# Pool mixer reworked: meta-token tail packed into four 32-partition groups, normalization folded into the band matrices, and work before the pooled matmuls reordered

A Trainium2 kernel in Tile, reviewed for correctness before it was run.

## The reference

~~~python
import math
import jax, jax.numpy as jnp
from jax import lax
import numpy as np
D_MODEL = 1024
BATCH = 1
SEQ = 256
DEPTH = 2
N_META = 16
N_MIXERS = 2
POOL_WINDOWS = (2, 4, 8, 16)
N_POOL_GROUPS = len(POOL_WINDOWS)
POOL_GROUP = D_MODEL // N_POOL_GROUPS
DIFF_HEAD_DIM = 64
DIFF_HEADS = D_MODEL // (2 * DIFF_HEAD_DIM)
D_FF = 256 * ((8 * D_MODEL // 3 + 255) // 256)
Q_BLOCK = 128
EPS = 1e-6
N_POOL_LAYERS = (DEPTH + 1) // 2
N_ATTN_LAYERS = DEPTH // 2
kernel_name = 'hybrid_pool_diffattn_macaron'
def rmsnorm(x, g):
    xf = x.astype(jnp.float32)
    y = xf * lax.rsqrt(jnp.mean(xf * xf, axis=-1, keepdims=True) + EPS)
    return (y * g.astype(jnp.float32)).astype(x.dtype)
def swiglu(h, w1, w3, w2):
    return (jax.nn.silu(h @ w1) * (h @ w3)) @ w2
def lambda_init_fn(layer_idx):
    return 0.8 - 0.6 * math.exp(-0.3 * layer_idx)
def causal_multiscale_pool(h, w, b, scale):
    bsz, L, D = h.shape
    hf = h.astype(jnp.float32)
    cs = jnp.pad(jnp.cumsum(hf, axis=1), ((0, 0), (1, 0), (0, 0)))
    hg = hf.reshape(bsz, L, N_POOL_GROUPS, POOL_GROUP)
    csg = cs.reshape(bsz, L + 1, N_POOL_GROUPS, POOL_GROUP)
    t = jnp.arange(L)
    pooled = []
    for g, win in enumerate(POOL_WINDOWS):
        lo = jnp.maximum(t + 1 - win, 0)
        cnt = (t + 1 - lo).astype(jnp.float32)
        pooled.append((csg[:, 1:, g] - csg[:, lo, g]) / cnt[None, :, None])
    pooled = jnp.stack(pooled, axis=2)
    diff = (pooled - hg).astype(h.dtype)
    y = jnp.einsum('blgc,gcd->blgd', diff, w) + b
    return y.reshape(bsz, L, D) * scale
def diff_attention(h, w_qkv, w_o, lq1, lk1, lq2, lk2, subln_g, lambda_init):
    bsz, L, D = h.shape
    H, d = DIFF_HEADS, DIFF_HEAD_DIM
    q, k, v = jnp.split(h @ w_qkv, 3, axis=-1)
    q = q.reshape(bsz, L, H, 2, d)
    k = k.reshape(bsz, L, H, 2, d)
    v = v.reshape(bsz, L, H, 2 * d)
    lam = (jnp.exp(jnp.sum(lq1.astype(jnp.float32) * lk1.astype(jnp.float32)))
           - jnp.exp(jnp.sum(lq2.astype(jnp.float32) * lk2.astype(jnp.float32)))
           + lambda_init)
    n_blk = -(-L // Q_BLOCK)
    Lp = n_blk * Q_BLOCK
    qb = jnp.pad(q, ((0, 0), (0, Lp - L), (0, 0), (0, 0), (0, 0)))
    qb = qb.reshape(bsz, n_blk, Q_BLOCK, H, 2, d).transpose(1, 0, 2, 3, 4, 5)
    key_pos = jnp.arange(L)
    neg = jnp.finfo(jnp.float32).min
    def block(args):
        qi, i = args
        s = jnp.einsum('bqhcd,bkhcd->bhcqk', qi, k).astype(jnp.float32) * (d ** -0.5)
        qpos = i * Q_BLOCK + jnp.arange(Q_BLOCK)
        mask = key_pos[None, :] <= qpos[:, None]
        p = jax.nn.softmax(jnp.where(mask, s, neg), axis=-1)
        a = p[:, :, 0] - lam * p[:, :, 1]
        return jnp.einsum('bhqk,bkhe->bqhe', a.astype(v.dtype), v)
    o = lax.map(block, (qb, jnp.arange(n_blk)))
    o = o.transpose(1, 0, 2, 3, 4).reshape(bsz, Lp, H, 2 * d)[:, :L]
    o = rmsnorm(o, subln_g) * (1.0 - lambda_init)
    return o.reshape(bsz, L, H * 2 * d) @ w_o
def setup_inputs(seed: int = 0) -> dict:
    key = jax.random.key(seed)
    ks = jax.random.split(key, 20)
    f32 = jnp.float32
    nrm = lambda k, s, sc: jax.random.normal(k, s, f32) * sc
    gain = lambda k, s: 1.0 + 0.02 * jax.random.normal(k, s, f32)
    NP, NA = N_POOL_LAYERS, N_ATTN_LAYERS
    return {
        'x': jax.random.normal(ks[0], (BATCH, SEQ, D_MODEL), f32),
        'meta_tokens': nrm(ks[1], (N_META, D_MODEL), 1.0),
        'ffn_norm_pre': gain(ks[2], (DEPTH, 2, D_MODEL)),
        'ffn_norm_post': gain(ks[3], (DEPTH, 2, D_MODEL)),
        'ffn_w1': nrm(ks[4], (DEPTH, 2, D_MODEL, D_FF), D_MODEL ** -0.5),
        'ffn_w3': nrm(ks[5], (DEPTH, 2, D_MODEL, D_FF), D_MODEL ** -0.5),
        'ffn_w2': nrm(ks[6], (DEPTH, 2, D_FF, D_MODEL), D_FF ** -0.5),
        'mix_norm_pre': gain(ks[7], (DEPTH, D_MODEL)),
        'mix_norm_post': gain(ks[8], (DEPTH, D_MODEL)),
        'pool_w': nrm(ks[9], (NP, N_POOL_GROUPS, POOL_GROUP, POOL_GROUP), POOL_GROUP ** -0.5),
        'pool_b': nrm(ks[10], (NP, N_POOL_GROUPS, POOL_GROUP), 0.01),
        'pool_scale': 1.0 + 0.1 * jax.random.normal(ks[11], (NP, D_MODEL), f32),
        'attn_w_qkv': nrm(ks[12], (NA, D_MODEL, 3 * D_MODEL), D_MODEL ** -0.5),
        'attn_w_o': nrm(ks[13], (NA, D_MODEL, D_MODEL), D_MODEL ** -0.5),
        'attn_lambda_q1': nrm(ks[14], (NA, DIFF_HEAD_DIM), 0.1),
        'attn_lambda_k1': nrm(ks[15], (NA, DIFF_HEAD_DIM), 0.1),
        'attn_lambda_q2': nrm(ks[16], (NA, DIFF_HEAD_DIM), 0.1),
        'attn_lambda_k2': nrm(ks[17], (NA, DIFF_HEAD_DIM), 0.1),
        'attn_subln': gain(ks[18], (NA, 2 * DIFF_HEAD_DIM)),
    }
def reference(x, meta_tokens, ffn_norm_pre, ffn_norm_post, ffn_w1, ffn_w3, ffn_w2,
              mix_norm_pre, mix_norm_post, pool_w, pool_b, pool_scale,
              attn_w_qkv, attn_w_o, attn_lambda_q1, attn_lambda_k1, attn_lambda_q2,
              attn_lambda_k2, attn_subln):
    bsz = x.shape[0]
    meta = jnp.broadcast_to(meta_tokens[None].astype(x.dtype), (bsz, N_META, x.shape[-1]))
    h = jnp.concatenate([meta, x], axis=1)
    for i in range(DEPTH):
        f = swiglu(rmsnorm(h, ffn_norm_pre[i, 0]), ffn_w1[i, 0], ffn_w3[i, 0], ffn_w2[i, 0])
        h = h + 0.5 * rmsnorm(f, ffn_norm_post[i, 0])
        hn = rmsnorm(h, mix_norm_pre[i])
        j = i // N_MIXERS
        if i % N_MIXERS == 0:
            m = causal_multiscale_pool(hn, pool_w[j], pool_b[j], pool_scale[j])
        else:
            m = diff_attention(hn, attn_w_qkv[j], attn_w_o[j], attn_lambda_q1[j],
                               attn_lambda_k1[j], attn_lambda_q2[j], attn_lambda_k2[j],
                               attn_subln[j], lambda_init_fn(i))
        h = h + rmsnorm(m, mix_norm_post[i])
        f = swiglu(rmsnorm(h, ffn_norm_pre[i, 1]), ffn_w1[i, 1], ffn_w3[i, 1], ffn_w2[i, 1])
        h = h + 0.5 * rmsnorm(f, ffn_norm_post[i, 1])
    return h[:, N_META:]
_drawn_inputs = setup_inputs
def setup_inputs(seed=0):
    import zlib
    import numpy as np
    out = dict(_drawn_inputs(seed))
    spreads = {}
    factors = {'ffn_norm_post': 3.119,
     'attn_lambda_q1': 200.0,
     'attn_subln': 200.0,
     'mix_norm_pre': 3.01,
     'mix_norm_post': 3.499}
    for name, (base, spread) in spreads.items():
        noise = np.random.default_rng([zlib.crc32(name.encode()), seed]).standard_normal(out[name].shape)
        drawn = base * np.exp(spread * noise) if base else spread * noise
        out[name] = __import__('jax').numpy.asarray(drawn.astype(out[name].dtype))
    for name, factor in factors.items():
        out[name] = (out[name] * factor).astype(out[name].dtype)
    return out
~~~

## The kernel before

This version passed the check below.

Parts that the change does not touch are left out, as marked.

~~~python
import math
from contextlib import ExitStack
import concourse.bass as bass
import concourse.tile as tile
from concourse import mybir
from concourse._compat import with_exitstack
from concourse.masks import make_identity
F32 = mybir.dt.float32
F32R = mybir.dt.float32r
AF = mybir.ActivationFunctionType
ALU = mybir.AluOpType
ENG = mybir.EngineType
PSUM = bass.MemoryType.PSUM
P = 128
D = 1024
NK = D // P
NMETA = 16
SEQ = 256
L = NMETA + SEQ
FF = 2816
NB = FF // P
H = 8
HD = 64
EPS = 1e-6
WINDOWS = (2, 4, 8, 16)
NEG = -3.0e38
LAMBDA_INIT = 0.8 - 0.6 * math.exp(-0.3)
UNIT = 1024
W2_CUT = (8, 7, 7)
RAW_BUFS = 6
WT_BUFS = 8
SLACK = 1
BETWEEN = 1
LAST_REFILL = (1, 0)
OUT_FIRST = 2
OUT_REFILL = (1, 1, 1, 1, 1)
OUT_HELD = 5
OUT_TABLE = 2
OUT_VECTOR = (2, 3)
EXACT = {L: 0, SEQ: 1}
FIRST_UNITS = 6
WARM_START = 8
UPLACE = 1
YORDER = (2, 0, 1, 3)
RMS_REFILL = (1, 1, 1)
SUM_REFILL = 0
LATE = 2
POOL_H = ((0, 1), (1, 2), (2, 4), (4, 6), (6, 8))
POOL_SQ = ((0, 2), (2, 4), (4, 6), (6, 8))
AHEAD = (0, 3, 4, 4, 4)
O1 = (0, 1, 2, 3, 4, 5, 6, 7)
O3 = (3, 4, 0, 5, 1, 6, 2, 7)
OA = (4, 5, 0, 6, 1, 7, 2, 3)
ORDER = (O1, O3, OA, OA, OA)
WARM0 = 12
WARM2 = 3
EARLY = (0, 3, 4)
BESIDE = (1, 2, 5)
REFILL = (0, 0, 0, 0, 0, 0, 0, 2)
C_FPRE, C_FPOST, C_MPRE, C_MPOST, C_PB, C_PS, C_SUB, C_META = 0, 32, 64, 80, 96, 104, 112, 113
C_ALL = 120
class Weights:
    def __init__(self, nc, raw_pool, pool, units):
        self.nc, self.raw_pool, self.pool, self.units = nc, raw_pool, pool, units
        self.raws, self.parts, self.firsts = {}, {}, {}
        self.loaded = self.highs = self.done = self.used = self.made = self.taken = 0
    def _load(self):
# ... lines 68 to 70 left out
        self.raws[u] = self.raw_pool.tile([P, UNIT], F32, tag="raw", name="raw")
        self.nc.sync.dma_start(out=self.raws[u][:, :n], in_=src)
        self.loaded += 1
    def _first(self, k):
        cuts = sorted({6 * k, 6 * k + 6, 8 * ((6 * k + 5) // 8)} | ({3} if k == 0 else set()))
        cuts = [c for c in cuts if 6 * k <= c <= 6 * k + 6]
        return [(a // 8, slice(a % 8 * P, a % 8 * P + (b - a) * P)) for a, b in zip(cuts, cuts[1:])]
    def first_load(self, k, engines):
        for (u, at), engine in zip(self._first(k), engines):
            if u not in self.raws:
                self.raws[u] = self.raw_pool.tile([P, UNIT], F32, tag="raw", name="raw")
                self.loaded += 1
            engine.dma_start(out=self.raws[u][:, at], in_=self.units[u][0][:, at])
    def first_high(self, k):
        for u, at in self._first(k):
            if u == self.highs:
                hi = self.pool.tile([P, UNIT], F32R, tag="whi", name="whi", bufs=WT_BUFS + 1)
                self.parts[u] = self.firsts[u] = [hi, self.pool.tile([P, UNIT], F32R, tag="wlo", name="wlo")]
                self.highs += 1
            copy = self.nc.vector.tensor_copy if at.start == k == 0 else self.nc.scalar.copy
            copy(self.firsts[u][0][:, at], self.raws[u][:, at])
    def first_low(self, k):
        for u, at in self._first(k):
# ... lines 94 to 103 left out
    def _high(self):
# ... lines 105 to 110 left out
        hi = self.pool.tile([P, UNIT], F32R, tag="whi", name="whi", bufs=WT_BUFS + 1)
        self.nc.scalar.copy(out=hi[:, :n], in_=self.raws[u][:, :n])
        self.parts[u] = [hi, None]
    def split(self, count=1):
        while count and self.done < len(self.units):
# ... lines 116 to 120 left out
            lo = self.pool.tile([P, UNIT], F32R, tag="wlo", name="wlo")
# ... lines 122 to 124 left out
            self.made += 1
            count -= 1
            self.load_ahead()
    def take(self):
# ... lines 129 to 136 left out
class Banks:
    def __init__(self, pools):
        self.pools, self.at = pools, 0
    def __call__(self):
        self.at += 1
        return self.pools[(self.at - 1) % len(self.pools)].tile([P, 512], F32, tag="bank", name="bank")
@with_exitstack
def trunk(ctx, tc, ht, w13a, w13b, w2t, w2n, wqkva, wqkv, wo, wp, lamv, mask, band, gpost, out):
    nc = tc.nc
    ctx.enter_context(tc.manual_schedule(engines={ENG.PE, ENG.Activation, ENG.DVE, ENG.SP}))
    const = ctx.enter_context(tc.tile_pool(name="const", bufs=1))
    act = ctx.enter_context(tc.tile_pool(name="act", bufs=1))
    raw_pool = ctx.enter_context(tc.tile_pool(name="raw", bufs=RAW_BUFS))
    wt = ctx.enter_context(tc.tile_pool(name="wt", bufs=WT_BUFS))
    tmp = ctx.enter_context(tc.tile_pool(name="tmp", bufs=2))
    units = []
    early = ExitStack()
    bands = early.enter_context(tc.tile_pool(name="bands", bufs=1, side="right")).tile([P, 4, 176], F32, name="bands")
    wps = []
    def up_units(i, b):
        return [(w13b[i, b - 3, c], 1024) for c in range(2)]
# ... lines 158 to 178 left out
    hv = act.tile([P, C_ALL + NK * L], F32, name="h")
    vt = hv[:, 0:C_ALL]
    hall = hv[:, C_ALL:].rearrange("p (a b) -> p a b", b=L)
    h = [hall[:, j, :] for j in range(NK)]
    btall = act.tile([P, NK, L], F32, name="bt")
    for j in range(NK):
        at = slice(C_ALL + j * L if j else 0, C_ALL + (j + 1) * L)
        nc.sync.dma_start(out=hv[:, at], in_=ht[:, at])
        w.first_load(j, (nc.sync, nc.sync) if j else (nc.scalar, nc.sync))
    ones = const.tile([P, P], F32, name="ones")
    nc.gpsimd.memset(ones, -0.5 / D)
    ones_r = const.tile([P, P], F32R, name="ones_r")
    nc.vector.tensor_copy(ones_r, ones)
    ones_e = const.tile([P, P], F32, name="ones_e")
    nc.gpsimd.memset(ones_e, -0.5 / P)
    eps_c = const.tile([P, 1], F32, name="eps_c")
    nc.gpsimd.memset(eps_c, EPS)
    zero_c = const.tile([P, 1], F32, name="zero_c")
    nc.gpsimd.memset(zero_c, 0.0)
    ident = const.tile([P, P], F32, name="ident")
    make_identity(nc, ident)
    dummy = const.tile([P, 1], F32, name="dummy")
    nc.scalar.activation(out=dummy, in_=eps_c, func=AF.Abs_reciprocal_sqrt)
    half = const.tile([P, 32], F32, name="half")
    pbs = const.tile([P, NK], F32, name="pbs")
    psg = const.tile([P, NK], F32, name="psg")
    subg = const.tile([P, 1], F32, name="subg")
    pfirst = const.tile([P, 2 * NK], F32, name="pfirst")
    pbg = const.tile([P, NK], F32, name="pbg")
# ... lines 208 to 213 left out
    def xcol(x, lo, hi):
        return x[0][:, lo:hi], x[1][:, lo:hi]
    def warm(bank, operand, count, n=256):
        idle = bank()
        for _ in range(count):
            nc.tensor.matmul(idle[:, :n], lhsT=operand[:, 0:P], rhs=operand[:, 0:n], start=True, stop=True)
    def newton(out, y, s, n, off):
        t = tmp.tile([P, L], F32, tag="nt", name="nt", bufs=1)[:, :n]
# ... lines 222 to 224 left out
    def rsqrt_table(s, n, eps, tag, width=L):
        y = tmp.tile([P, width], F32, tag=f"ny{tag}", name="ny", bufs=1)[:, :n]
        nc.scalar.activation(out=y, in_=s, func=AF.Abs_reciprocal_sqrt, scale=-2.0, bias=eps_c if eps else zero_c)
        return y
    def rsqrt(s, n, eps, tag, width=L, ahead=None):
        y = rsqrt_table(s, n, eps, tag, width)
        if ahead is not None:
            table(ahead, y[:, 0:1])
        newton(y, y, s, n, -0.5 * EPS if eps else 0.0)
        return y
    def table(func, src):
        nc.scalar.activation(out=dummy, in_=src, func=func)
    class Residual:
# ... lines 238 to 244 left out
        def begin(self):
            n = self.n
            for j, (a, b) in enumerate(self.post.ab):
                t = tmp.tile([P, L], F32, tag="rt", name="rt")
# ... lines 249 to 256 left out
        def refine(self):
            n, post = self.n, self.post
            post.begin_refine()
            t = tmp.tile([P, L], F32, tag="rt", name="rt")
# ... lines 261 to 264 left out
        def part(self, j, low):
            if self.pairs:
                return self.pairs[j][:, low * self.n:(low + 1) * self.n]
            return act.tile([P, L], F32R, tag=f"x{'lo' if low else 'hi'}{j}", name="x")
        def product(self, j):
            n = self.n
            t = tmp.tile([P, L], F32, tag="rt", name="rt")
            nc.vector.tensor_tensor(t[:, :n], self.post.bt[j][:, :n], self.post.r[:, :n], ALU.mult)
            self.t = t
        def tile(self, j, after=None):
# ... lines 275 to 285 left out
            sq = tmp.tile([P, L], F32, tag="rsq", name="rsq", bufs=3)
# ... lines 287 to 297 left out
        def flush(self):
# ... lines 299 to 302 left out
            acc = tmp.tile([P, L], F32, tag="acc", name="acc")
            nc.vector.tensor_tensor(acc[:, :n], self.acc[:, :n], sq[:, :n], ALU.add)
            self.acc = acc
    class Start(Residual):
        def begin(self):
            pass
        def tile(self, j, after=None):
            hi = act.tile([P, L], F32R, tag=f"xhi{j}", name="xhi")
            lo = act.tile([P, L], F32R, tag=f"xlo{j}", name="xlo")
# ... lines 312 to 316 left out
            sq = tmp.tile([P, L], F32, tag="rsq", name="rsq", bufs=3)
# ... lines 318 to 323 left out
    class Post:
        def __init__(self, n, gains, next_gain, ahead):
            self.n, self.gains, self.next, self.ahead, self.acc = n, gains, next_gain, ahead, None
            self.r = None
# ... lines 328 to 331 left out
        def first(self, j, beside=False):
# ... lines 333 to 336 left out
            b = act.tile([P, L], F32, tag=f"xhi{j}", name="b")
# ... lines 338 to 342 left out
        def old(self, j, beside=False):
            n, g = self.n, vt[:, self.next + j:self.next + j + 1]
            a = act.tile([P, L], F32, tag=f"xlo{j}", name="a")
# ... lines 346 to 350 left out
        def new(self, j, y, gain, bias):
            b = act.tile([P, L], F32, tag=f"xhi{j}", name="b")
# ... lines 353 to 365 left out
        def squared(self, j, y, scale=1.0, bias=0.0, add=True):
            n = self.n
            sq = tmp.tile([P, L], F32, tag="sq", name="sq", bufs=3)
# ... lines 369 to 372 left out
        def add(self, j):
# ... lines 374 to 376 left out
            else:
                acc = tmp.tile([P, L], F32, tag="pacc", name="pacc")
# ... lines 379 to 388 left out
        def near_square(self, j, y):
            sq = tmp.tile([P, L], F32R, tag="rsq", name="sqr", bufs=3)
# ... lines 391 to 406 left out
        def begin_refine(self):
            self.c = tmp.tile([P, L], F32, tag="nt", name="nt", bufs=1)[:, :self.n]
# ... lines 409 to 411 left out
        def finish(self):
            self.r = tmp.tile([P, L], F32, tag="r1", name="r1", bufs=1)
            nc.vector.scalar_tensor_tensor(self.r[:, :self.n], self.c, 1.5, self.y, ALU.add, ALU.mult)
    def first_blocks(res, us, spans, sums, refill, order):
# ... lines 416 to 426 left out
        res.begin()
        ahead = sum(x is not None for x in res.hi)
        for k in range(ahead):
            go(k, [(0, res.hi[k]), (1, res.hi[k])], start=k == 0)
            if k == EXACT[res.n] and res.post.near:
                res.post.exact()
                res.refine()
        for i, k in enumerate(order):
            last = i == NK - 1
            res.tile(k, None if last else order[i + 1])
            hi, lo = res.x[k]
            if k >= ahead:
                go(k, [(0, hi)], start=k == 0)
                if last:
                    sums()
                go(k, [(1, hi)])
            elif last:
                sums()
            go(k, [(0, lo)], stop=last)
            left = 6 if last else 6 * min(order[i + 1:]) // 8
            w.refill(refill[i], held=max(SLACK, len(taken) - left))
    class Gate:
        def __init__(self, n, r2, pool, per_block):
            self.n, self.r2, self.pool, self.per_block, self.paired = n, r2, pool, per_block, False
            self.parts = {}
        def scale(self, u1):
            a = tmp.tile([P, L], F32, tag="ua", name="ua", bufs=3)
            nc.vector.tensor_tensor(a[:, :self.n], self.sum(u1), self.r2[:, :self.n], ALU.mult)
            return a
        def sum(self, u):
# ... lines 457 to 459 left out
            t = tmp.tile([P, L], F32, tag="nt", name="us", bufs=1)[:, :n]
            nc.vector.tensor_reduce(t, u[:, :2 * n].rearrange("p (a b) -> p b a", a=2), mybir.AxisListType.X, ALU.add)
            return t
        def silu(self, a):
            self.s = a
            nc.scalar.activation(out=a[:, :self.n], in_=a[:, :self.n], func=AF.Silu)
            return a
        def product(self, b, s, u3):
            n, name = self.n, f"{b}" if self.per_block else ""
            bufs = 1 if self.per_block else 5
            nc.vector.tensor_tensor(s[:, :n], self.sum(u3), s[:, :n], ALU.mult)
            hi = self.pool.tile([P, n], F32R, tag="ghi" + name, name="ghi", bufs=bufs)
            lo = self.pool.tile([P, n], F32R, tag="glo" + name, name="glo", bufs=bufs)
            nc.scalar.copy(out=hi, in_=s[:, :n])
            self.parts[b] = (hi, lo)
            self.left = (lo, s, hi)
# ... lines 476 to 478 left out
        def group(self, us):
            ss = [self.silu(self.scale(us[2 * b])) for b in range(3)]
            left = []
            for b in range(3):
                self.product(b, ss[b], us[2 * b + 1])
                left.append(self.left)
            w.refill(1)
# ... lines 486 to 488 left out
    def ffn(i, res, ps, post):
        n = L
        def bank():
            return ps.tile([P, 512], F32, tag="bank", name="bank")
        with tc.tile_pool(name=f"ffn{i}", bufs=1, reuse_waits="tile") as gp:
            us = [bank() for _ in range(6)]
            s2 = bank()
            first_blocks(res, us, [n] * 6,
                         lambda: nc.tensor.matmul(s2[:, :n], lhsT=ones, rhs=res.acc, start=True, stop=True),
                         REFILL, ORDER[i])
            r2 = rsqrt(s2[:, :n], n, True, "r2", ahead=AF.Silu)
            post.acc = tmp.tile([P, L], F32, tag="pacc", name="pacc")
            nc.vector.tensor_scalar(post.acc, s2[:, :n], -0.5 * EPS, -2.0 * EPS * D / P, ALU.add, ALU.mult)
            gate = Gate(n, r2, gp, True)
            gate.group(us)
            for b in range(3, NB):
                u1, u3 = bank(), bank()
                for c, u in enumerate((u1, u3)):
# ... lines 507 to 509 left out
                    if c == 0:
                        s = gate.silu(gate.scale(u1))
                        w.refill(2)
                    else:
                        gate.product(b, s, u3)
                        w.refill(1)
                        gate.low()
            table(AF.Abs_reciprocal_sqrt, gate.s[:, 0:1])
            for j in range(NK):
# ... lines 519 to 522 left out
                for q, m in enumerate(W2_CUT):
                    parts = w.take()
                    for o in range(m):
                        if near:
# ... lines 527 to 529 left out
                            left.append((a[0], x[1]))
                        else:
                            mm3(y[:, :n], wcol(parts, o * P), gate.parts[b], b == 0, b == NB - 1)
                        b += 1
                    if j < NK - 1 or q == 0:
                        w.refill(2)
                if near:
                    post.near_square(j, y[:, :n])
                    post.rms_near(bank)
                    for q, (a, x) in enumerate(left):
                        nc.tensor.matmul(y[:, :n], lhsT=a, rhs=x, start=False, stop=q == len(left) - 1,
                                         skip_group_check=True)
                post.squared(j, y[:, :n])
                if j < NK - 1:
                    post.scaled(j, y[:, :n])
                    post.first(j)
                if i == 0 and j in (2, 3, 4, 5):
                    for q in (2 * j - 4, 2 * j - 3):
                        wps.append(act.tile([P, 256], F32, tag=f"xlo{q}", name="wp"))
                        nc.sync.dma_start(out=wps[q], in_=wp[q // 4][:, (q % 4) * 256:(q % 4 + 1) * 256])
                        nc.gpsimd.tensor_scalar(wps[q], wps[q], vt[:, C_MPRE + q:C_MPRE + q + 1], None, ALU.mult)
                if i == 0 and j == 1:
                    nc.sync.dma_start(out=bands, in_=band)
            if not post.near:
                post.rms(bank, False, RMS_REFILL[i])
            post.scaled(NK - 1, y[:, :n])
    def pool_mix(old, ps, post):
        def bank():
            return ps.tile([P, 512], F32, tag="bank", name="bank")
        tok = ((0, P), (P, 2 * P), (L - P, L))
        z = [[bank() for _ in tok] for _ in range(2)]
        sums = bank()[:, 0:3]
        idle = bank()
        warm(lambda: idle, ones, WARM0, P)
        def inner(j):
            g = j // 2
            for ti, (t0, t1) in enumerate(tok):
                nc.tensor.matmul(z[g // 2][ti][:, (g % 2) * 256:(g % 2 + 1) * 256],
                                 lhsT=h[j][:, t0:t1], rhs=wps[j], start=j % 2 == 0, stop=j % 2 == 1)
        with tc.tile_pool(name="poolw", bufs=1, reuse_waits="tile") as pw:
            sq = pw.tile([P, NK, L], F32, name="psq")
            zs = [pw.tile([P, D], F32, name=f"zs{ti}", tag=f"zs{ti}") for ti in range(3)]
            ys = []
            old.begin_refine()
            t = tmp.tile([P, L], F32, tag="rt", name="rt")
            nc.vector.tensor_tensor(t, btall[:, 0], old.y, ALU.mult)
            old.slope()
            nc.vector.scalar_tensor_tensor(t, old.c, 1.5, t, ALU.add, ALU.mult)
            nc.vector.tensor_tensor(h[0], h[0], t, ALU.add)
            old.finish()
            for lo, hi in POOL_H[1:]:
                t = pw.tile([P, 3, L], F32, tag="pt", name="pt", bufs=2)[:, :hi - lo]
                nc.vector.tensor_tensor(t, btall[:, lo:hi], old.r.unsqueeze(1).to_broadcast([P, hi - lo, L]), ALU.mult)
                nc.vector.tensor_tensor(hall[:, lo:hi], hall[:, lo:hi], t, ALU.add)
            for lo, hi in POOL_SQ:
                nc.scalar.activation(out=sq[:, lo:hi], in_=hall[:, lo:hi], func=AF.Square)
            for j in range(NK - LATE):
                inner(j)
            acc = pw.tile([P, 2, L], F32, name="pacc2")
            nc.vector.tensor_tensor(acc, sq[:, 0:2], sq[:, 2:4], ALU.add)
            nc.vector.tensor_tensor(acc, acc, sq[:, 4:6], ALU.add)
            nc.vector.tensor_tensor(acc, acc, sq[:, 6:8], ALU.add)
            nc.vector.tensor_tensor(acc[:, 0], acc[:, 0], acc[:, 1], ALU.add)
            for ti, (t0, t1) in enumerate(tok):
                nc.tensor.matmul(sums[:, ti:ti + 1], lhsT=acc[:, 0, t0:t1], rhs=ones[:, 0:1], start=True, stop=True)
            for j in range(NK - LATE, NK):
                inner(j)
            for j in range(post.ahead):
                post.old(j)
            r2 = rsqrt(sums, 3, True, "rc", 3)
            def normed(q):
                at = slice(q * 512, (q + 1) * 512)
                nc.scalar.mul(out=zs[0][:, at], in_=z[q][0], mul=r2[:, 0:1])
                nc.vector.tensor_scalar(zs[1][:, at], z[q][1], r2[:, 1:2], None, ALU.mult)
                if q:
                    nc.vector.tensor_scalar(zs[2][:, at], z[q][2], r2[:, 2:3], None, ALU.mult)
                else:
                    nc.scalar.mul(out=zs[2][:, at], in_=z[q][2], mul=r2[:, 2:3])
            def pooled(j):
                y = bank()
                ys.append(y)
                g = j // 2
                c = slice(j * P, (j + 1) * P)
                nc.tensor.matmul(y[:, P:SEQ], lhsT=zs[1][:, c], rhs=bands[:, g, 0:P], start=True, stop=True)
                nc.tensor.matmul(y[:, 0:P + NMETA], lhsT=zs[0][:, c], rhs=bands[:, g, 0:P + NMETA],
                                 start=False, stop=True, skip_group_check=True)
                ends = y.rearrange("p (a b) -> p a b", b=SEQ)[:, :, 0:NMETA]
                nc.tensor.matmul(ends, lhsT=zs[2][:, c],
                                 rhs=bands[:, g, P + NMETA:].rearrange("p (a b) -> p a b", b=NMETA),
                                 start=False, stop=True, skip_group_check=True)
                post.squared(j, y[:, :L], vt[:, C_PS + j:C_PS + j + 1], pbs[:, j:j + 1], add=False)
                if j:
                    post.add(j - 1)
            def scaled(j, vector=False):
                post.scaled(j, ys[j][:, :L], pbg[:, j:j + 1], vector)
            def first(j):
                post.new(j, ys[j][:, :L], pfirst[:, j:j + 1], pfirst[:, NK + j:NK + j + 1])
            normed(0)
            normed(1)
            for j in range(NK):
                pooled(j)
                if j == 0:
                    first(0)
                if j in EARLY:
                    scaled(j, True)
            s = bank()
            warm(lambda: s, ones, WARM2, P)
            for j in range(1, post.ahead):
                first(j)
            for j in BESIDE:
# ... lines 640 to 644 left out
    def attention(res, ap, mask_t, nlam, lam, bank_of):
# ... lines 646 to 650 left out
        def evac_q(hh, q):
            qf = ap.tile([P, SEQ], F32, tag="qf", name="qf", bufs=3)
            nc.vector.tensor_tensor(qf, q[:, :SEQ], st["r2"][:, :SEQ], ALU.mult)
            st[hh] = {"q": qf}
        def evac_k(hh, k):
            kf = ap.tile([P, L], F32, tag="kf", name="kf", bufs=3)
            nc.vector.tensor_tensor(kf[:, NMETA:], k[:, :SEQ], st["r2"][:, :SEQ], ALU.mult)
            nc.vector.tensor_tensor(kf[:, :NMETA], k[:, SEQ:L], st["r2"][:, SEQ:L], ALU.mult)
            st[hh]["k"] = kf
        def evac_v(hh, v):
            vf = ap.tile([P, L], F32, tag="vf", name="vf", bufs=3)
            nc.scalar.copy(out=vf[:, NMETA:], in_=v[:, :SEQ])
            nc.scalar.copy(out=vf[:, :NMETA], in_=v[:, SEQ:L])
            st[hh]["v"] = vf
        def scores(hh):
            qf, kf = st[hh]["q"], st[hh]["k"]
            out_s = []
            for c in range(2):
                rows = slice(c * HD, (c + 1) * HD)
                b = bank()
                nc.tensor.matmul(b[:, 0:144], lhsT=qf[rows, :P], rhs=kf[rows, :144], start=True, stop=True)
# ... lines 672 to 674 left out
        def vtrans(hh):
            vf = st[hh]["v"]
            b = bank()
            for i, at in enumerate((NMETA, NMETA + P, 0)):
                nc.tensor.transpose(b[:, i * P:(i + 1) * P], vf[:, at:at + P], ident)
            vh = ap.tile([P, 3 * P], F32, tag="vh", name="vh", bufs=3)
            rc = st["rc"]
            for c in range(3):
                nc.scalar.mul(out=vh[:, c * P:(c + 1) * P], in_=b[:, c * P:(c + 1) * P], mul=rc[:, c:c + 1])
            st[hh]["vh"] = vh
        def softmax_max(hh, sb):
            mx = ap.tile([P, 4], F32, tag="mx", name="mx")
            es = []
            for c in range(2):
                for i, (s, m, n) in enumerate(((sb[c][:, 0:144], mask_t[:, 128:L], 144), (sb[c][:, 144:144 + L], mask_t, L))):
                    t = ap.tile([P, n], F32, tag=f"sc{c}{i}", name="sc")
# ... lines 691 to 695 left out
        def softmax_exp(hh):
            es, mx = st[hh]["es"]
            sm = ap.tile([P, 4], F32, tag="sm", name="sm")
            for q in range(4):
                nc.scalar.activation(out=es[q], in_=es[q], func=AF.Exp, scale=HD ** -0.5, bias=mx[:, q:q + 1],
                                     accum_out=sm[:, q:q + 1])
            st[hh]["sm"] = sm
        def softmax_mix(hh):
# ... lines 704 to 708 left out
            for i, n in ((0, 144), (1, L)):
                a = ap.tile([P, n], F32, tag=f"a{i}", name="a", bufs=3)
# ... lines 711 to 713 left out
        def atrans(hh):
# ... lines 715 to 721 left out
            at = ap.tile([P, 3 * P], F32, tag="at", name="at")
            am = ap.tile([P, 2 * P], F32, tag="am", name="am")
            nc.scalar.copy(out=at, in_=b1[:, 0:3 * P])
            nc.scalar.copy(out=am, in_=b2[:, 0:2 * P])
            st[hh]["at"] = (at, am)
        def mix(hh):
# ... lines 728 to 733 left out
            sq = ap.tile([P, SEQ], F32, tag="osq", name="osq")
            nc.scalar.activation(out=sq, in_=o[:, :SEQ], func=AF.Square)
            st[hh]["o"] = (o, sq)
        def norm(hh):
            n = SEQ
            o, sq = st[hh]["o"]
            s = bank()
            nc.tensor.matmul(s[:, :n], lhsT=ones_e, rhs=sq, start=True, stop=True)
            y = ap.tile([P, SEQ], F32, tag="oy", name="oy")
            nc.scalar.activation(out=y, in_=s[:, :n], func=AF.Ln, scale=-2.0, bias=eps_c)
            nc.scalar.activation(out=y, in_=y, func=AF.Exp, scale=-0.5)
            st[hh]["n"] = (s, y)
        def scale_o(hh):
            n = SEQ
            o = st[hh]["o"][0]
            s, y = st[hh]["n"]
            newton(y, y, s[:, :n], n, -0.5 * EPS)
            of = ap.tile([P, SEQ], F32, tag="of", name="of")
            nc.vector.scalar_tensor_tensor(of, o[:, :SEQ], subg, y, ALU.mult, ALU.mult)
            st[hh]["of"] = of
        def split_o(hh):
            of = st[hh]["of"]
            hi = ap.tile([P, SEQ], F32R, tag=f"ohi{hh}", name="ohi", bufs=1)
            lo = ap.tile([P, SEQ], F32R, tag=f"olo{hh}", name="olo", bufs=1)
            nc.scalar.copy(out=hi, in_=of)
            nc.vector.tensor_tensor(lo, of, hi.bitcast(F32), ALU.subtract)
            o_parts[hh] = (hi, lo)
        us = [bank() for _ in range(6)]
        spans = [SEQ, L, L] * 2
        s2 = bank()
        def sums():
            nc.vector.memset(s2[:, 300:303], 0.0)
            nc.tensor.matmul(s2[:, :L], lhsT=ones, rhs=res.acc, start=True, stop=True)
            for ti, m in enumerate((P, P, NMETA)):
                nc.tensor.matmul(s2[:m, 300 + ti:301 + ti], lhsT=res.acc[:, ti * P:ti * P + m], rhs=ones[:, 0:1],
                                 start=True, stop=True)
        first_blocks(res, us, spans, sums, REFILL, ORDER[3])
# ... lines 771 to 915 left out
    def last_ffn(res, fp, ubank, ybank, epsb):
        n = SEQ
        us = [ubank() for _ in range(3)] + [ybank() for _ in range(3)]
        s2 = ybank()
        def sums():
            nc.tensor.matmul(s2[:, :n], lhsT=ones, rhs=res.acc[:, :n], start=True, stop=True)
            for t in range(2):
# ... lines 923 to 931 left out
        gp = fp.tile([P, D], F32, name="gp")
        nc.sync.dma_start(out=gp, in_=gpost)
        hn = [fp.tile([P, D], F32, name=f"hn{t}", tag=f"hn{t}") for t in range(2)]
        def down(b):
            parts = w.take()
            g = gs.pop(b)
            for t in range(2):
                for d in range(2):
                    mm3(ys[t][d], xcol(g, t * P, (t + 1) * P), wcol(parts, d * 512, 512), b == 0, b == NB - 1)
        for b in range(3, NB):
            u1, u3 = ubank(), ubank()
            for c, u in enumerate((u1, u3)):
# ... lines 944 to 949 left out
                if c == 0:
                    s = gate.silu(gate.scale(u1))
                    w.refill(2)
                else:
                    gate.product(b, s, u3)
                    w.refill(1)
                    gate.low()
            if b == 3:
                ys = [[ybank(), ybank()] for _ in range(2)]
            down(b - 3)
            w.refill(1)
            if b in (8, 10, 12, 14):
                t, d = divmod((b - 8) // 2, 2)
                tr = ubank()
                for q in range(4):
                    nc.tensor.transpose(tr[:, q * P:(q + 1) * P], h[4 * d + q][:, t * P:(t + 1) * P], ident)
                nc.scalar.copy(out=hn[t][:, d * 512:(d + 1) * 512], in_=tr)
        table(AF.Abs_reciprocal_sqrt, gate.s[:, 0:1])
        last = [(w.take(), gs.pop(b)) for b in range(NB - 3, NB)]
        for t in range(2):
            ms = fp.tile([P, 2], F32, tag="ms", name="ms", bufs=2)
            yg = fp.tile([P, D], F32, tag="yg", name="yg", bufs=2)
            junk = fp.tile([P, 512], F32, tag="junk", name="junk", bufs=1)
            o = fp.tile([P, D], F32, tag="o", name="o", bufs=2)
            for d in range(2):
                y = ys[t][d]
                for q, (parts, g) in enumerate(last):
                    mm3(y, xcol(g, t * P, (t + 1) * P), wcol(parts, d * 512, 512), False, q == 2)
                nc.scalar.activation(out=junk, in_=y, func=AF.Square, scale=1.0 / 32.0, accum_out=ms[:, d:d + 1])
                if d == 0:
                    part = fp.tile([P, 1], F32, tag="part", name="part", bufs=2)
                    nc.vector.tensor_tensor(part, ms[:, 0:1], epsb[:, t:t + 1], ALU.add)
                else:
                    v = fp.tile([P, 1], F32, tag="v", name="v", bufs=2)
                    r = fp.tile([P, 1], F32, tag="r", name="r", bufs=2)
                    q = fp.tile([P, 1], F32, tag="q", name="q", bufs=2)
                    nc.scalar.activation(out=r, in_=ms[:, 1:2], func=AF.Abs_reciprocal_sqrt, bias=part)
                    nc.vector.tensor_scalar(v, ms[:, 1:2], part, -0.5, ALU.add, ALU.mult)
                c = slice(d * 512, (d + 1) * 512)
                nc.vector.scalar_tensor_tensor(yg[:, c], y, 0.5, gp[:, c], ALU.mult, ALU.mult)
            nc.vector.scalar_tensor_tensor(q, r, r, v, ALU.mult, ALU.mult)
            nc.vector.scalar_tensor_tensor(r, q, 1.5, r, ALU.add, ALU.mult)
            for q, (c0, c1) in enumerate(((0, 512), (512, 768), (768, 1024))):
                nc.vector.scalar_tensor_tensor(o[:, c0:c1], yg[:, c0:c1], r, hn[t][:, c0:c1], ALU.mult, ALU.add)
                (nc.scalar if t and q == 1 else nc.sync).dma_start(out=out[t, :, c0:c1], in_=o[:, c0:c1])
    mp0, mp1 = C_MPOST, C_MPOST + NK
    with tc.tile_pool(name="ps", bufs=8, space=PSUM) as ps:
        warm(lambda: ps.tile([P, 512], F32, tag="bank", name="bank"), ones, WARM_START, P)
        post = Post(L, half[:, 0:8], C_MPRE, AHEAD[0])
        ffn(0, Start(None, C_FPRE), ps, post)
        nc.vector.tensor_tensor(pbs, vt[:, C_PB:C_PB + NK], vt[:, C_PS:C_PS + NK], ALU.mult)
        nc.vector.tensor_tensor(psg, vt[:, C_PS:C_PS + NK], vt[:, mp0:mp1], ALU.mult)
        nc.vector.tensor_tensor(pbg, pbs, vt[:, mp0:mp1], ALU.mult)
        nc.vector.tensor_tensor(pfirst[:, :NK], psg, vt[:, C_FPRE + 8:C_FPRE + 16], ALU.mult)
        nc.vector.tensor_tensor(pfirst[:, NK:], pbg, vt[:, C_FPRE + 8:C_FPRE + 16], ALU.mult)
        nc.vector.tensor_scalar(subg, vt[:, C_SUB:C_SUB + 1], 1.0 - LAMBDA_INIT, None, ALU.mult)
        old, post = post, Post(L, psg, C_FPRE + 8, AHEAD[1])
        pool_mix(old, ps, post)
        early.close()
        res = Residual(post, C_FPRE + 8)
# ... lines 1010 to 1014 left out
        res = Residual(post, C_MPRE + 8)
        post = Post(SEQ, vt[:, mp1:mp1 + NK], C_FPRE + 24, AHEAD[4])
        late = ExitStack()
        ap = late.enter_context(tc.tile_pool(name="attn", bufs=2, reuse_waits="tile"))
        mask_t = ap.tile([P, L], F32, name="mask_t", bufs=1)
        nc.sync.dma_start(out=mask_t, in_=mask)
        lam_t = ap.tile([P, 4, HD], F32, name="lam_t", bufs=1)
        nc.sync.dma_start(out=lam_t, in_=lamv)
        lp = ap.tile([P, 2, HD], F32, name="lp", bufs=1)
        ls = ap.tile([P, 2], F32, name="ls", bufs=1)
        nlam = ap.tile([P, 1], F32, name="nlam", bufs=1)
        bank_of = [lambda: ps.tile([P, 512], F32, tag="bank", name="bank")]
        o_parts, steps = attention(res, ap, mask_t, nlam, (lam_t, lp, ls), bank_of)
    with ExitStack() as stack:
        pools = [stack.enter_context(tc.tile_pool(name=f"bank{i}", bufs=4 if i == UPLACE else 1, space=PSUM,
# ... lines 1030 to 1035 left out
        with tc.tile_pool(name="ffn3", bufs=1, reuse_waits="tile") as fp:
            epsb = fp.tile([P, 56], F32, name="epsb")[:, 0:2]
            pairs = [fp.tile([P, 2 * SEQ], F32R, name=f"xp{j}", tag=f"xp{j}") for j in range(NK)]
            last_ffn(Residual(post, C_FPRE + 24, pairs), fp, ubank, ybank, epsb)
def _layout(x, meta_tokens, ffn_norm_pre, ffn_norm_post, ffn_w1, ffn_w3, ffn_w2, mix_norm_pre, mix_norm_post,
            pool_w, pool_b, pool_scale, attn_w_qkv, attn_w_o, attn_lambda_q1, attn_lambda_k1, attn_lambda_q2,
            attn_lambda_k2, attn_subln):
    import numpy as np
    c = np.ascontiguousarray
    def cols(a):
        return np.asarray(a).reshape(-1, P).T
    def first(a):
        n = a.shape[0]
        a = a.transpose(0, 2, 1, 3, 4).reshape(n, P, 6, 8 * P)
        return c(a.transpose(0, 2, 1, 3))
    h0 = np.concatenate([np.asarray(x)[0], np.asarray(meta_tokens)], axis=0)
    vec = np.zeros((P, C_ALL), np.float32)
    packed = [cols(a) for a in (ffn_norm_pre, ffn_norm_post, mix_norm_pre, mix_norm_post, pool_b, pool_scale, attn_subln)]
    vec[:, :C_META + 1] = np.concatenate(packed + [np.arange(P)[:, None] < NMETA], axis=1)
    r = {"ht": c(np.concatenate([vec, h0.T.reshape(NK, P, L).transpose(1, 0, 2).reshape(P, NK * L)], axis=1))}
    both = np.stack([np.asarray(ffn_w1), np.asarray(ffn_w3)], axis=2)
    both = both.reshape(4, 2, NK, P, NB, P).transpose(0, 2, 3, 4, 1, 5)
    r["w13a"] = first(both[:, :, :, :3].reshape(4, NK, P, 6, P))
    r["w13b"] = c(both[:, :, :, 3:].transpose(0, 3, 4, 2, 1, 5)).reshape(4, NB - 3, 2, P, NK * P)
    w2 = np.asarray(ffn_w2)
    r["w2t"] = c(w2.reshape(4, NB, P, NK, P)[:3].transpose(0, 3, 2, 1, 4)).reshape(3, NK, P, NB * P)
    r["w2n"] = c(w2.reshape(4, NB, P, D)[3])
    qkv = np.asarray(attn_w_qkv)[0].reshape(NK, P, 3, H, P)
    r["wqkva"] = first(qkv[:, :, :, :2].transpose(0, 1, 3, 2, 4).reshape(1, NK, P, 6, P))[0]
    r["wqkv"] = c(qkv[:, :, :, 2:].transpose(3, 2, 1, 0, 4)).reshape(H - 2, 3, P, NK * P)
    r["wo"] = c(np.asarray(attn_w_o)[0].reshape(H, P, NK, P).transpose(2, 1, 0, 3)).reshape(NK, P, H * P)
    r["wp"] = c(np.asarray(pool_w)[0].reshape(2, 2, 2, P, 256).transpose(0, 3, 1, 2, 4)).reshape(2, P, 1024)
    lam = np.concatenate([np.asarray(a) for a in (attn_lambda_q1, attn_lambda_k1, attn_lambda_q2, attn_lambda_k2)], axis=0)
    r["lamv"] = c(np.broadcast_to(lam[None], (P, 4, HD)))
    q = np.arange(P)[:, None]
    key = np.arange(L)[None, :]
    r["mask"] = np.where(key <= q + 144, 0.0, NEG).astype(np.float32)
    win = np.array(WINDOWS)[None, :, None]
    d = np.arange(P + NMETA)[None, None, :] - np.arange(P)[:, None, None]
    inside = np.where((d >= 0) & (d < win), 1.0 / win, 0.0) - (d == 0)
    t = np.arange(2 * NMETA)
    d = np.concatenate([t[NMETA:], t[:NMETA]])[None, None, :] - t[:NMETA, None, None]
    count = np.minimum(np.concatenate([t[NMETA:], t[:NMETA]]) + 1, win)
    ends = np.zeros((P, 4, 2 * NMETA))
    ends[P - NMETA:] = np.where((d >= 0) & (d < win), 1.0 / count, 0.0) - (d == 0)
    r["band"] = c(np.concatenate([inside, ends], axis=2).astype(np.float32))
    r["gpost"] = c(np.broadcast_to(np.asarray(ffn_norm_post)[1, 1][None], (P, D)))
    return r
def kernel(**inputs):
    import numpy as _np
    import concourse.bacc as _bacc
    import concourse.tile as _tile
    from concourse.bass_utils import run_bass_kernel_spmd as _run
    laid = _layout(**inputs)
    nc = _bacc.Bacc("TRN2", target_bir_lowering=False, num_devices=1)
    arrays, args = {}, []
    for name, a in laid.items():
        arrays[f"in_{name}"] = a
        args.append(nc.dram_tensor(f"in_{name}", a.shape, mybir.dt.from_np(a.dtype), kind="ExternalInput").ap())
    args.append(nc.dram_tensor("out_0", (2, P, D), F32, kind="ExternalOutput").ap())
# ... lines 1096 to 1098 left out
    got = _np.asarray(r.results[0]["out_0"])
    return got.reshape(1, SEQ, D)
~~~

## The change

The pool mixer used a third full 128-token pass only to get the 16 meta tokens. The change computes those rows as 32-token matmuls, one group per 32-partition quadrant of a single bank, and lays out the tail band to match. The per-token rsqrt is moved from the 1024-wide products onto the small band matrices, so PSUM can be evacuated before the statistic is ready. The residual update is done in pairs, and two of the next layer's gain products move into a gap between the squares.

~~~diff
--- before.py
+++ after.py
@@ -43,17 +43,14 @@
 UPLACE = 1
 YORDER = (2, 0, 1, 3)
 RMS_REFILL = (1, 1, 1)
 SUM_REFILL = 0
-LATE = 2
-POOL_H = ((0, 1), (1, 2), (2, 4), (4, 6), (6, 8))
-POOL_SQ = ((0, 2), (2, 4), (4, 6), (6, 8))
 AHEAD = (0, 3, 4, 4, 4)
 O1 = (0, 1, 2, 3, 4, 5, 6, 7)
 O3 = (3, 4, 0, 5, 1, 6, 2, 7)
 OA = (4, 5, 0, 6, 1, 7, 2, 3)
 ORDER = (O1, O3, OA, OA, OA)
-WARM0 = 12
+WARM0 = 14
 WARM2 = 3
 EARLY = (0, 3, 4)
 BESIDE = (1, 2, 5)
 REFILL = (0, 0, 0, 0, 0, 0, 0, 2)
@@ -555,80 +552,109 @@
             post.scaled(NK - 1, y[:, :n])
     def pool_mix(old, ps, post):
         def bank():
             return ps.tile([P, 512], F32, tag="bank", name="bank")
-        tok = ((0, P), (P, 2 * P), (L - P, L))
+        tok = ((0, P), (P, 2 * P))
         z = [[bank() for _ in tok] for _ in range(2)]
+        ze = bank()
         sums = bank()[:, 0:3]
         idle = bank()
         warm(lambda: idle, ones, WARM0, P)
         def inner(j):
             g = j // 2
             for ti, (t0, t1) in enumerate(tok):
                 nc.tensor.matmul(z[g // 2][ti][:, (g % 2) * 256:(g % 2 + 1) * 256],
                                  lhsT=h[j][:, t0:t1], rhs=wps[j], start=j % 2 == 0, stop=j % 2 == 1)
+        def inner_ends():
+            for j in (0, 2, 4, 6, 1, 3, 5, 7):
+                g = slice(j // 2 * 32, j // 2 * 32 + 32)
+                nc.tensor.matmul(ze[g, 0:256], lhsT=h[j][:, L - 32:L], rhs=wps[j], start=j % 2 == 0, stop=j % 2 == 1)
         with tc.tile_pool(name="poolw", bufs=1, reuse_waits="tile") as pw:
             sq = pw.tile([P, NK, L], F32, name="psq")
-            zs = [pw.tile([P, D], F32, name=f"zs{ti}", tag=f"zs{ti}") for ti in range(3)]
+            zs = [pw.tile([P, D], F32, name=f"zs{ti}", tag=f"zs{ti}") for ti in range(2)]
             ys = []
             old.begin_refine()
-            t = tmp.tile([P, L], F32, tag="rt", name="rt")
-            nc.vector.tensor_tensor(t, btall[:, 0], old.y, ALU.mult)
+            t = pw.tile([P, 2, L], F32, tag="pt", name="pt", bufs=3)
+            each = [P, 2, L]
+            nc.vector.tensor_tensor(t, btall[:, 0:2], old.y.unsqueeze(1).to_broadcast(each), ALU.mult)
             old.slope()
-            nc.vector.scalar_tensor_tensor(t, old.c, 1.5, t, ALU.add, ALU.mult)
-            nc.vector.tensor_tensor(h[0], h[0], t, ALU.add)
+            nc.vector.scalar_tensor_tensor(t, old.c.unsqueeze(1).to_broadcast(each), 1.5, t, ALU.add, ALU.mult)
+            nc.vector.tensor_tensor(hall[:, 0:2], hall[:, 0:2], t, ALU.add)
             old.finish()
-            for lo, hi in POOL_H[1:]:
-                t = pw.tile([P, 3, L], F32, tag="pt", name="pt", bufs=2)[:, :hi - lo]
-                nc.vector.tensor_tensor(t, btall[:, lo:hi], old.r.unsqueeze(1).to_broadcast([P, hi - lo, L]), ALU.mult)
-                nc.vector.tensor_tensor(hall[:, lo:hi], hall[:, lo:hi], t, ALU.add)
-            for lo, hi in POOL_SQ:
-                nc.scalar.activation(out=sq[:, lo:hi], in_=hall[:, lo:hi], func=AF.Square)
-            for j in range(NK - LATE):
+            acc = pw.tile([P, 2, L], F32, name="pacc2")
+            more = {}
+            def product(lo):
+                more[lo] = pw.tile([P, 2, L], F32, tag="pt", name="pt", bufs=3)
+                nc.vector.tensor_tensor(more[lo], btall[:, lo:lo + 2], old.r.unsqueeze(1).to_broadcast(each), ALU.mult)
+            def total(lo):
+                nc.vector.tensor_tensor(hall[:, lo:lo + 2], hall[:, lo:lo + 2], more[lo], ALU.add)
+            product(2)
+            total(2)
+            product(4)
+            product(6)
+            total(4)
+            total(6)
+            for lo in (0, 2, 4, 6):
+                nc.scalar.activation(out=sq[:, lo:lo + 2], in_=hall[:, lo:lo + 2], func=AF.Square)
+                if lo == 2:
+                    post.old(0)
+                    post.old(1)
+            for j in range(NK):
                 inner(j)
-            acc = pw.tile([P, 2, L], F32, name="pacc2")
+            nc.scalar.copy(out=zs[0][:, 0:512], in_=z[0][0])
+            nc.scalar.copy(out=zs[1][:, 0:512], in_=z[0][1])
             nc.vector.tensor_tensor(acc, sq[:, 0:2], sq[:, 2:4], ALU.add)
             nc.vector.tensor_tensor(acc, acc, sq[:, 4:6], ALU.add)
             nc.vector.tensor_tensor(acc, acc, sq[:, 6:8], ALU.add)
             nc.vector.tensor_tensor(acc[:, 0], acc[:, 0], acc[:, 1], ALU.add)
             for ti, (t0, t1) in enumerate(tok):
                 nc.tensor.matmul(sums[:, ti:ti + 1], lhsT=acc[:, 0, t0:t1], rhs=ones[:, 0:1], start=True, stop=True)
-            for j in range(NK - LATE, NK):
-                inner(j)
-            for j in range(post.ahead):
+            for g in range(4):
+                nc.tensor.matmul(sums[g * 32:g * 32 + 32, 2:3], lhsT=acc[:, 0, L - 32:L], rhs=ones[:, 0:1],
+                                 start=True, stop=True)
+            inner_ends()
+            for j in range(2, post.ahead):
                 post.old(j)
+            nc.scalar.copy(out=zs[0][:, 512:1024], in_=z[1][0])
+            nc.vector.tensor_copy(zs[1][:, 512:1024], z[1][1])
             r2 = rsqrt(sums, 3, True, "rc", 3)
-            def normed(q):
-                at = slice(q * 512, (q + 1) * 512)
-                nc.scalar.mul(out=zs[0][:, at], in_=z[q][0], mul=r2[:, 0:1])
-                nc.vector.tensor_scalar(zs[1][:, at], z[q][1], r2[:, 1:2], None, ALU.mult)
-                if q:
-                    nc.vector.tensor_scalar(zs[2][:, at], z[q][2], r2[:, 2:3], None, ALU.mult)
-                else:
-                    nc.scalar.mul(out=zs[2][:, at], in_=z[q][2], mul=r2[:, 2:3])
+            zse = pw.tile([P, 256], F32, name="zse")
+            sb = pw.tile([P, 4, 176 + P], F32, name="sb")
+            rest = slice(1, 4)
+            nc.vector.tensor_scalar(sb[:, 0, 176:], bands[:, 0, 0:P], r2[:, 1:2], None, ALU.mult)
+            nc.scalar.mul(out=sb[:, 0, 0:P + NMETA], in_=bands[:, 0, 0:P + NMETA], mul=r2[:, 0:1])
+            nc.gpsimd.tensor_scalar(sb[:, 0, P + NMETA:176], bands[:, 0, P + NMETA:], r2[:, 2:3], None, ALU.mult)
+            nc.scalar.copy(out=zse, in_=ze[:, 0:256])
+            nc.vector.tensor_scalar(sb[:, rest, 176:], bands[:, rest, 0:P], r2[:, 1:2], None, ALU.mult)
+            nc.vector.tensor_scalar(sb[:, rest, 0:P + NMETA], bands[:, rest, 0:P + NMETA], r2[:, 0:1], None, ALU.mult)
+            nc.gpsimd.tensor_scalar(sb[:, rest, P + NMETA:176], bands[:, rest, P + NMETA:], r2[:, 2:3], None, ALU.mult)
             def pooled(j):
                 y = bank()
                 ys.append(y)
                 g = j // 2
                 c = slice(j * P, (j + 1) * P)
-                nc.tensor.matmul(y[:, P:SEQ], lhsT=zs[1][:, c], rhs=bands[:, g, 0:P], start=True, stop=True)
-                nc.tensor.matmul(y[:, 0:P + NMETA], lhsT=zs[0][:, c], rhs=bands[:, g, 0:P + NMETA],
+                nc.tensor.matmul(y[:, P:SEQ], lhsT=zs[1][:, c], rhs=sb[:, g, 176:], start=True, stop=True)
+                nc.tensor.matmul(y[:, 0:P + NMETA], lhsT=zs[0][:, c], rhs=sb[:, g, 0:P + NMETA],
                                  start=False, stop=True, skip_group_check=True)
-                ends = y.rearrange("p (a b) -> p a b", b=SEQ)[:, :, 0:NMETA]
-                nc.tensor.matmul(ends, lhsT=zs[2][:, c],
-                                 rhs=bands[:, g, P + NMETA:].rearrange("p (a b) -> p a b", b=NMETA),
+            def pooled_ends(j):
+                ends = ys[j].rearrange("p (a b) -> p a b", b=SEQ)[:, :, 0:NMETA]
+                nc.tensor.matmul(ends, lhsT=zse[:, j % 2 * P:(j % 2 + 1) * P],
+                                 rhs=sb[:, j // 2, P + NMETA:176].rearrange("p (a b) -> p a b", b=NMETA),
                                  start=False, stop=True, skip_group_check=True)
-                post.squared(j, y[:, :L], vt[:, C_PS + j:C_PS + j + 1], pbs[:, j:j + 1], add=False)
+                post.squared(j, ys[j][:, :L], vt[:, C_PS + j:C_PS + j + 1], pbs[:, j:j + 1], add=False)
                 if j:
                     post.add(j - 1)
             def scaled(j, vector=False):
                 post.scaled(j, ys[j][:, :L], pbg[:, j:j + 1], vector)
             def first(j):
                 post.new(j, ys[j][:, :L], pfirst[:, j:j + 1], pfirst[:, NK + j:NK + j + 1])
-            normed(0)
-            normed(1)
+            pooled(0)
             for j in range(NK):
-                pooled(j)
+                if j == 0:
+                    pooled(1)
+                elif j > 1:
+                    pooled(j)
+                pooled_ends(j)
                 if j == 0:
                     first(0)
                 if j in EARLY:
                     scaled(j, True)
@@ -1075,10 +1101,12 @@
     inside = np.where((d >= 0) & (d < win), 1.0 / win, 0.0) - (d == 0)
     t = np.arange(2 * NMETA)
     d = np.concatenate([t[NMETA:], t[:NMETA]])[None, None, :] - t[:NMETA, None, None]
     count = np.minimum(np.concatenate([t[NMETA:], t[:NMETA]]) + 1, win)
+    each = np.where((d >= 0) & (d < win), 1.0 / count, 0.0) - (d == 0)
     ends = np.zeros((P, 4, 2 * NMETA))
-    ends[P - NMETA:] = np.where((d >= 0) & (d < win), 1.0 / count, 0.0) - (d == 0)
+    for g in range(4):
+        ends[g * 32 + NMETA:g * 32 + 32, g] = each[:, g]
     r["band"] = c(np.concatenate([inside, ends], axis=2).astype(np.float32))
     r["gpost"] = c(np.broadcast_to(np.asarray(ffn_norm_post)[1, 1][None], (P, D)))
     return r
 def kernel(**inputs):
~~~

## The check

The check is the build for the chip, then a run in the instruction-level simulator with its race detector on. The run must end, and the outputs must be finite and agree with the reference within bounds. The ways it can end:

A. it passes
B. a data race: two accesses to the same memory (SBUF, PSUM or DRAM) that nothing orders, a PSUM bank conflict among them
C. a semaphore race: a wait that different increments can meet, or an increment or clear that is not ordered with a wait and can change what the wait sees
D. deadlock or hang: instructions wait on each other for ever, whether the build finds the cycle, the simulator stops, or the run times out
E. NaN or inf turns up in an output or on the way
F. wrong values: finite, but they differ from the reference by more than the check allows
G. a read of memory that was never written or still holds another tile's data, or an access out of bounds
H. the build refuses the kernel: no space, an operand or instruction that the hardware rules do not allow, or a check of the builder such as low-precision accumulation
I. the chip stops the program with an error

## The review, before the run

**Tail layout: safe.** `ze[g, 0:256]` puts tokens 240..271 of group g on partitions 32g..32g+31, so the meta tokens are rows 16..31 of each quadrant. `ends[g * 32 + NMETA:g * 32 + 32, g] = each[:, g]` matches, and `each` has shape (16, 4, 32). Column 2 of `sums` repeats the same 32 tokens in each quadrant, so `r2[:, 2:3]` lines up. Other rows of the tail band are zero times finite values. `zse[:, j % 2 * P:...]` picks the right channel half.

**Band scaling: safe.** The token is the contraction partition, so scaling `bands` rows by `r2` equals scaling `zs`. `sb` has 304 columns. Columns 0:144, 144:176 and 176:304 are all written, for group 0 and for groups 1..3.

**PSUM bits: safe.** The interleaved order (0,2,4,6,1,3,5,7) opens four groups in one bank, but each is in its own quadrant. The Trainium skill's PSUM page gives the zero region as bank × written quadrants. In `sums`, `start=True` clears bits, not the data of columns 0 and 1. For `ys`, the tail matmul still follows both main matmuls of its bank.

**Banks: safe.** There are 4 z, `ze`, `sums` and `idle`, seven instead of eight. All are evacuated by instructions written before `pooled(1)`, and the extra y held in flight fits.

**SBUF: probably safe.** `poolw` grows from 29,696 to 31,488 bytes per partition. The ffn pool's 22 blocks of ghi/glo take 47,872 while `bands` is also alive. `pt` has four tiles over three slots, and the fourth waits only for `t`, already consumed.

**Output at partition 96: small doubt.** Matmuls into start partitions 32, 64 and 96 are new here. The skill allows 0/32/64/96, but a builder check cannot be excluded.

**Slots of tag `xlo0`/`xlo1`: least trust.** The pool weights live in `act.tile([P, 256], F32, tag=f"xlo{q}", name="wp")`. `Post.old` writes `act.tile([P, L], F32, tag=f"xlo{j}", name="a")`. The pool is the same and `act` has `bufs=1`, so `post.old(0)` gets its slot only after the last reader of `wps[0]`.

Formerly every `inner(j)` preceded the `post.old` loop. Now `post.old(0)` and `post.old(1)` stand inside the square loop, at `if lo == 2`. The last reader of `wps[0]` is now `inner_ends()`, written after the `sums` matmuls. PE, Activation, DVE and SP are all under `manual_schedule`, so each keeps its written order.

The body of `old` is hidden. Its placement between two `nc.scalar.activation` squares, exactly where ACT waits for `total(4)`, points to ACT. On ACT the chain is:

1. ACT: square(0:2), square(2:4), `old(0)`. `old(0)` waits for the slot of `wps[0]`.
2. The slot is freed by PE's `inner_ends` matmul with j=0.
3. In PE order that follows the `sums` matmuls, which read `acc`.
4. `acc` is made on DVE from `sq[:, 4:6]` and `sq[:, 6:8]`.
5. Those squares are on ACT, behind `old(0)`.

That is a closed cycle, and no extra bank or buffer in the new code breaks it. If `old` ran on DVE, the `acc` adds would sit behind it and the cycle would close as well. Only GpSimd, which is outside the manual engines, would escape: it could wait without holding up squares or sums. `old(2)` is written after `inner_ends`, so it is safe.

**Races and numerics: safe.** Tile orders the h updates, the `zse` copy and the `pooled_ends` writes through ordinary dependencies. The arithmetic changes only in where the scale is applied and, in the update of `h[1]`, in the order of the factors.

Chances: A 18, B 2, C 1, D 63, E 1, F 3, G 3, H 8, I 1.

Forecast: D.

## The result

The version deadlocked.

~~~text
DeadlockException: Deadlock detected!
Tile raw_3015 (needed by I-3016, InstDMACopy from kernel.py::69) is waiting for a slot of tag 'raw' (without tag= or offset=, a tile's tag is its name) of pool 'raw' (bufs=6); all of that tag's slots are held by raw_2368, raw_2410, raw_2437, raw_2464, raw_2500, raw_2553.
Tile a_2613 (needed by I-2614, InstActivation from kernel.py::346) is waiting for a slot of tag 'xlo0' of pool 'act' (bufs=1); all of that tag's slots are held by wp_2087.
If the tiles on a line above must be live at the same time, raise bufs= for their tag or give some of them another tag.
  line 1124, in kernel: with _tile.TileContext(nc) as tc:
~~~

## The repair

A later version passed the same check. Against the failing version:

~~~diff
--- before.py
+++ after.py
@@ -589,47 +589,46 @@
                 nc.vector.tensor_tensor(hall[:, lo:lo + 2], hall[:, lo:lo + 2], more[lo], ALU.add)
             product(2)
             total(2)
             product(4)
             product(6)
             total(4)
             total(6)
             for lo in (0, 2, 4, 6):
                 nc.scalar.activation(out=sq[:, lo:lo + 2], in_=hall[:, lo:lo + 2], func=AF.Square)
-                if lo == 2:
-                    post.old(0)
-                    post.old(1)
             for j in range(NK):
                 inner(j)
+            for j in range(2):
+                post.old(j)
             nc.scalar.copy(out=zs[0][:, 0:512], in_=z[0][0])
             nc.scalar.copy(out=zs[1][:, 0:512], in_=z[0][1])
             nc.vector.tensor_tensor(acc, sq[:, 0:2], sq[:, 2:4], ALU.add)
             nc.vector.tensor_tensor(acc, acc, sq[:, 4:6], ALU.add)
             nc.vector.tensor_tensor(acc, acc, sq[:, 6:8], ALU.add)
             nc.vector.tensor_tensor(acc[:, 0], acc[:, 0], acc[:, 1], ALU.add)
             for ti, (t0, t1) in enumerate(tok):
                 nc.tensor.matmul(sums[:, ti:ti + 1], lhsT=acc[:, 0, t0:t1], rhs=ones[:, 0:1], start=True, stop=True)
             for g in range(4):
                 nc.tensor.matmul(sums[g * 32:g * 32 + 32, 2:3], lhsT=acc[:, 0, L - 32:L], rhs=ones[:, 0:1],
                                  start=True, stop=True)
             inner_ends()
-            for j in range(2, post.ahead):
-                post.old(j)
             nc.scalar.copy(out=zs[0][:, 512:1024], in_=z[1][0])
             nc.vector.tensor_copy(zs[1][:, 512:1024], z[1][1])
             r2 = rsqrt(sums, 3, True, "rc", 3)
             zse = pw.tile([P, 256], F32, name="zse")
             sb = pw.tile([P, 4, 176 + P], F32, name="sb")
             rest = slice(1, 4)
             nc.vector.tensor_scalar(sb[:, 0, 176:], bands[:, 0, 0:P], r2[:, 1:2], None, ALU.mult)
             nc.scalar.mul(out=sb[:, 0, 0:P + NMETA], in_=bands[:, 0, 0:P + NMETA], mul=r2[:, 0:1])
             nc.gpsimd.tensor_scalar(sb[:, 0, P + NMETA:176], bands[:, 0, P + NMETA:], r2[:, 2:3], None, ALU.mult)
             nc.scalar.copy(out=zse, in_=ze[:, 0:256])
+            for j in range(2, post.ahead):
+                post.old(j)
             nc.vector.tensor_scalar(sb[:, rest, 176:], bands[:, rest, 0:P], r2[:, 1:2], None, ALU.mult)
             nc.vector.tensor_scalar(sb[:, rest, 0:P + NMETA], bands[:, rest, 0:P + NMETA], r2[:, 0:1], None, ALU.mult)
             nc.gpsimd.tensor_scalar(sb[:, rest, P + NMETA:176], bands[:, rest, P + NMETA:], r2[:, 2:3], None, ALU.mult)
             def pooled(j):
                 y = bank()
                 ys.append(y)
                 g = j // 2
                 c = slice(j * P, (j + 1) * P)
                 nc.tensor.matmul(y[:, P:SEQ], lhsT=zs[1][:, c], rhs=sb[:, g, 176:], start=True, stop=True)
~~~

## Which parts matter

Each of these was run through the same check:

- only the part of the repair at lines 598 to 603 (from `if lo == 2:`) of the failing version: passed the check
- only the part of the repair at lines 615 to 616 (from `for j in range(2, post.ahead):`) of the failing version: was refused by the build ("IndexError: list index out of range /   line 1031, in trunk: pool_mix(old, ps, post) /   line 662, in pool_mix: first(j)")

## Why

**The slot and its users, in code order.** The weight tile `wps[0]` comes first. In `ffn(0)` at `j == 2` it is made by `act.tile([P, 256], F32, tag=f"xlo{q}", name="wp")` with q = 0, so it takes the one slot of tag `xlo0` (`act` has `bufs=1`).

The waiter comes next. `post.old(0)`, under `if lo == 2:` after the second square, makes `act.tile([P, L], F32, tag=f"xlo{j}", name="a")` of the same tag.

Three matmuls that read `wps[0]` are written after the waiter: the two of `inner(0)`, and the first of `inner_ends()`, whose order begins with 0. The waiter can take the slot only when all three have run.

**The cycle.** PE, Activation, DVE and SP are under `manual_schedule`, and the cycle follows if each keeps its written order.

1. ACT runs the squares for `lo` 0 and 2, then reaches the activation in `old(0)`. The message names it: `a_2613 (needed by I-2614, InstActivation from kernel.py::346)`, held up by `wp_2087`.
2. `inner(0)` is not the obstacle. It needs `h[0]` and `wps[0]`, and neither depends on a later square.
3. The first matmul of `inner_ends()` stands on PE behind the `sums` matmuls, which read `acc`.
4. DVE can do the first `acc` add, from `sq[:, 0:2]` and `sq[:, 2:4]`. The next add needs `sq[:, 4:6]`, and the one after needs `sq[:, 6:8]`.
5. Both of those squares are on ACT, behind `old(0)`.

ACT therefore waits for PE, PE for DVE, and DVE for ACT. `old(1)` has the same shape with `wps[1]`, but stands behind `old(0)`.

**The `raw` line of the message.** In code order the six holders, `raw_2368` to `raw_2553`, bear lower numbers than the stalled activation, and the waiting load, `raw_3015`, a higher one. That load is the `dma_start` in `Weights._load`. The copies that read raw tiles in `_high` run on ACT, so a stalled ACT would stop raw slots from being freed. This looks like a consequence of the cycle. The bodies of `_high` and `split` are partly left out, so which instruction holds each slot is not shown. The repair leaves `bufs=6` as it was and passed, so six raw slots are enough once the cycle is gone.

**What cures it.** The part at lines 598 to 603 alone passed. It removes the `if lo == 2:` block and puts `for j in range(2): post.old(j)` after the `inner` loop.

`old(0)` still stands before `inner_ends()` in the code and still waits for its first matmul. What changed is that all four squares now precede `old(0)` on ACT. DVE can finish `acc`, PE can run the `sums` matmuls and `inner_ends()`, and the slot is freed. This removes the cycle and does not merely silence the check.

**What has nothing to do with it.** Moving the loop `for j in range(2, post.ahead)` to after the `zse` copy is not needed. With `AHEAD[1] = 3` that loop is `old(2)` alone.

Run by itself, the part at lines 615 to 616 only deletes the loop, so `old(2)` is never called. The build stops at `first(j)` with `IndexError: list index out of range`. That run says nothing about the deadlock. Deletion and new place together, without the first part, were not run; `old(0)` would keep its failing place.

**Not settled.** Whether tags of their own for the weight tiles would also pass, and fit in SBUF, was not run.

## On a chip

The build stops with the exception, so no program reaches a chip. If the same engine orders and slot waits were emitted as semaphore waits, Activation, PE and DVE would wait for one another for ever; the Trainium skill's page on debugging hangs lists an unsatisfiable set of semaphore waits as a usual cause of a hang. This rests on the code and that page, and was not run.

## The review in hindsight

The review was right in letter and cause. The deciding step was to treat two differently named tiles as one slot: `tag=f"xlo{q}"` for the weights and `tag=f"xlo{j}"` for `a`. It then noticed that "The last reader of `wps[0]` is now `inner_ends()`, written after the `sums` matmuls", and followed that matmul back through `acc` to the two squares behind `old(0)`.

Most of the body of `old` was left out. The review inferred Activation from where the call stands, and showed that DVE would close a cycle as well, so the forecast did not hang on the choice between those two; it named GpSimd as the engine that would escape. The message confirms an `InstActivation` within `old`.

It also ended the chain at the right link. The squares standing behind `old(0)` close the loop, not merely a reader of `wps[0]` written later. The repair keeps that later reader and passes. No real flaw shows. The smaller doubts it left open, SBUF space and matmul outputs starting at partition 96, are unchanged in the passing version and so did no harm.

## What to carry to other kernels

When a call that first writes a tile is moved earlier, list every reader of the tile that holds the same tag, including readers the same change adds later. For each reader written after the moved call, trace what that reader needs, through the other in-order engines too, and check that neither it nor anything it needs stands behind the moved call on the call's engine. Waiting for a reader written later is not itself a fault: the passing version still does so, without a cycle, because the squares that reader depends on are now issued first.
